# A change to a kernel

A Trainium2 kernel in raw Bass. Each change is traced through the code before it is run; then its result is given, and at the end why.

## The inputs

From the reference program:

~~~python
D_MODEL = 1024
BATCH = 1
SEQ = 512
DEPTH = 1
GDN_HEADS = 8
GDN_DK = 128
GDN_DV = 128
GDN_CONV = 4
CHUNK = 64
SC_WIDTH = D_MODEL
SC_CONV = 3
D_FF_RAW = (8 * D_MODEL + 2) // 3
D_FF = (D_FF_RAW + 255) // 256 * 256
EPS = 1e-6
N_MOD = 6
QK_W = GDN_HEADS * GDN_DK
V_W = GDN_HEADS * GDN_DV
QKV_W = 2 * QK_W + V_W
Q_OFF = 0
K_OFF = Q_OFF + QK_W
V_OFF = K_OFF + QK_W
Z_OFF = V_OFF + V_W
A_OFF = Z_OFF + V_W
BETA_OFF = A_OFF + GDN_HEADS
SCB_OFF = BETA_OFF + GDN_HEADS
SCC_OFF = SCB_OFF + SC_WIDTH
SCX_OFF = SCC_OFF + SC_WIDTH
GA_OFF = SCX_OFF + SC_WIDTH
GB_OFF = GA_OFF + D_MODEL
IN_COLS = GB_OFF + D_MODEL
DEPTH_2 = 2
N_MIXERS = 4
NORM_EPS = 1e-6
ROPE_THETA = 10000.0
HEAD_DIM = 64
NEG_INF = -1e30
POOL_WINDOWS = (2, 4, 8, 16)
POOL_GROUP = D_MODEL // len(POOL_WINDOWS)
DIFF_HEADS = D_MODEL // (2 * HEAD_DIM)
DIFF_SUBLN_EPS = 1e-5
Q_BLOCK = 128
LRU_WIDTH = D_MODEL
LRU_BLOCKS = D_MODEL // HEAD_DIM
LRU_BLOCK_DIM = LRU_WIDTH // LRU_BLOCKS
LRU_CONV = 4
def setup_inputs(seed=0):
    out = dict(first_inputs(seed))
    for name, value in second_inputs(seed + 1).items():
        if name != "x":
            out[name + "_2"] = value
    return out
def setup_inputs(seed=0):
    import zlib
    import numpy as np
    out = dict(_drawn_inputs(seed))
    spreads = {}
    factors = {'norm1_w': 6.455,
     'gdn_norm_w': 64.0,
     'norm2_w': 64.0,
     'diff_lam_q1_2': 4.619,
     'diff_lam_k1_2': 3.298,
     'diff_lam_k2_2': 2.911,
     'ffn_conv_b_2': 4.737,
     'gdn_a_log': 3.138}
    for name, (base, spread) in spreads.items():
        noise = np.random.default_rng([zlib.crc32(name.encode()), seed]).standard_normal(out[name].shape)
        drawn = base * np.exp(spread * noise) if base else spread * noise
        out[name] = jnp.asarray(drawn.astype(out[name].dtype))
    for name, factor in factors.items():
        out[name] = (out[name] * factor).astype(out[name].dtype)
    return out
~~~

## The kernel

This version passes the check below. Parts that the changes do not touch are left out, as marked.

~~~python
from contextlib import ExitStack
import numpy as np
import concourse.bass as bass
from concourse import mybir
F32, F32R, I32 = mybir.dt.float32, mybir.dt.float32r, mybir.dt.int32
ALU = mybir.AluOpType
ACT = mybir.ActivationFunctionType
AX_X = mybir.AxisListType.X
MULT, ADD, SUB = ALU.mult, ALU.add, ALU.subtract
P = 128
T = 512
D = 1024
# ... lines 13 to 17 left out
UPS = KF // 2
# ... lines 19 to 21 left out
LEVELS = 6
# ... lines 23 to 32 left out
V_CONV, V_SCONV, V_GNW, V_SUB = 128, 224, 248, 249
# ... lines 34 to 45 left out
S_KB, S_KBEG, S_KDEC, S_G = 52, 56, 60, 64
# ... lines 47 to 50 left out
def constants():
# ... lines 52 to 63 left out
    masks = np.zeros((P, LEVELS, P), np.float32)
    for n in range(LEVELS):
# ... lines 66 to 81 left out
    def __init__(self, n0, step=0, i=0):
        self.n0, self.step, self.i = n0, step, i
        self.slot, self.raw = n0 % RING, n0 % 2
        self.before = n0 + step * i
        self.loads = n0 // 2 + (step // 2) * i
    def ahead(self):
        return Tile(self.n0 + RING, self.step, self.i)
# ... lines 89 to 93 left out
    def out(self, j, i):
        b = self.banks[j]
        loop = self.banks.count(b) * i if self.times > 1 else 0
        return b, self.base[b] + self.banks[:j].count(b) + loop
    def after_first(self):
        base = [n + self.banks.count(b) for b, n in enumerate(self.base)]
        return Stage(self.tile0 + self.tiles, self.tiles, base, self.banks, self.times - 1)
class Stream:
    def __init__(self):
        self.tiles, self.outs = 0, [0] * 8
    def stage(self, tiles, banks, times=1):
        s = Stage(self.tiles, tiles, tuple(self.outs), tuple(banks), times)
        self.tiles += tiles * times
        for b in range(8):
            self.outs[b] += s.banks.count(b) * times
        return s
PE_STEPS = ["kv_tokens", "g_rows", "kk_qk", "kb_rows", "x_pairs", "q_tokens"]
DVE_STEPS = ["kss", "decay_arg", "g_left", "kb", "kb_decay", "lower", "u_pairs", "u0", "q_g", "qk"]
ACT_STEPS = ["k_squares", "exp_decay", "exp_g", "exp_g_rows", "exp_last", "exp_left", "x_pairs", "q_squares"]
# ... lines 113 to 123 stand in the diff
    DVE_STEPS += [f"v_new{_n}"] + ([f"state{_n}"] if _n < NC - 1 else [])
PE_STEPS += ["ada_turns", "o_turn"]
DVE_STEPS += ["o_mean", "ada_sum", "ada_f_sum", "ada", "ada_f", "o_scale", "g_col", "o_gate", "o_lo"]
HEAD_FILL = {name: 1 for name in PE_STEPS if name not in ["q_tokens"] + [f"u{_n}" for _n in range(LEVELS - 1)]}
HEAD_FILL.update(kb_rows=2, x_pairs=3, o_turn=2)
LAST_FILL = dict(HEAD_FILL, y1=2, y2=2, y3=2, y4=2, y5=2, v_new0=2, ada_turns=2)
LAST_FILL["w"] = LAST_FILL["u5"] = 1
LAST_FILL["o_turn"] = 40 - (sum(LAST_FILL.values()) - LAST_FILL["o_turn"])
LAST_FILL["tail"] = 8
assert sum(HEAD_FILL.values()) == 32 and sum(LAST_FILL.values()) == 48 and LAST_FILL["o_turn"] in (1, 2, 3)
ATT_PE = ["scores0", "scores1", "v_turn", "scores2", "scores3"] + [f"turn{_q}" for _q in range(NC)] + ["pv", "sums", "rows"]
ATT_ACT = ["exp0", "exp1", "v_hi", "exp2", "turn0", "exp3", "turn1", "turn2", "turn3", "o", "squares", "hi"]
ATT_DVE = ["max0", "neg0"]
for _n in range(NC):
    ATT_DVE += [f"max{_n + 1}", f"neg{_n + 1}"] if _n + 1 < NC else []
    ATT_DVE += ["v_lo"] if _n == 1 else []
    ATT_DVE += [f"recip{_n}", f"lam{_n}", f"second{_n}", f"a{_n}"]
    ATT_DVE += [f"turn_lo{_n - 2}"] if _n >= 2 else []
# ... lines 142 to 145 left out
def ahead_of_heads(steps):
    return 4 if steps is DVE_STEPS else 1
def step(steps, name, h):
    return len(steps) * h + (ahead_of_heads(steps) + 1 + steps.index(name))
def heads(steps, h):
    return len(steps) * h + ahead_of_heads(steps)
def last_head(name, h):
    return heads(DVE_STEPS, h) - len(DVE_STEPS[DVE_STEPS.index(name) + 1:])
def block_kernel(nc, a, out):
# ... lines 155 to 158 left out
    HEAD = stream.stage(8, [0, 1, 0, 7, 1, 0, 6, 1], H - 1)
# ... lines 160 to 189 left out
    with ctx:
# ... lines 191 to 206 left out
        masks = sb("masks", [P, LEVELS, P])
        vec = sb("vec", [P, 4 * P])
# ... lines 209 to 222 left out
        wide = place[0]
        end = nc.sbuf_usable_end // 64 * 64
        ident, ones = cst[:, C_ID:C_ID + P], cst[:, C_ONE:C_ONE + P]
        one_col = cst[:, C_ONE:C_ONE + 1]
        inv_d_col = cst[:, C_INVD:C_INVD + 1]
        x_tok = sb("x_tok", [P, NC, D], at=wide)
        pack = sb("pack", [P, 4, P], at=wide + 16384)
        ada0 = sb("ada0", [P, KD, 2 * D], at=wide + 18432)
        ada0_sum = sb("ada0_sum", [P, 2 * D], at=wide + 18432 + 65536)
        ab_f = sb("ab_f", [P, T], at=wide)
        ab = [sb(f"ab{n}", [P, NC, 2 * H], at=wide + 2048 + 256 * n) for n in range(7)]
        og_hi = sb("og_hi", [P, H, T], F32R, at=end - 65536)
        og_lo = sb("og_lo", [P, H, T], F32R, at=end - 49152)
        sc_out = sb("sc_out", [P, KD, T], at=end - 32768)
        ga_t = sb("ga_t", [P, KD, T], at=end - 16384)
# ... lines 238 to 244 stand in the diff
        assert work + 2048 * len(names) + 4096 + 3072 <= end - 65536
        sc_hi = sb("sc_hi", [P, KD, T], F32R, at=work)
        sc_lo = sb("sc_lo", [P, KD, T], F32R, at=work + 16384)
        gb_t = x
        yb = sb("yb", [P, T], at=work + 32768)
        act_hi = sb("act_hi", [P, KF, T], F32R, at=wide)
        act_lo = sb("act_lo", [P, KF, T], F32R, at=wide + 2048 * KF)
        bands = sb("bands", [P, NC, len(WINDOWS), BAND], at=wide)
        z_tok = sb("z_tok", [P, NC, D], at=wide + 9216)
        shift_z = sb("shift_z", [P, D], at=wide + 25600)
        cross, scaled_sq = tmp[:, 0], tmp[:, 1]
        names = ["swap", "rot", "v_f", "o_s", "o_n", "o_sq"]
        at = {n: sb("at_" + n, [P, T], at=wide + 2048 * j) for j, n in enumerate(names)}
        at.update({n: sb("at_" + n, [P, T], at=wide + 4096 * KF + 2048 * j) for j, n in enumerate(("cos", "sin"))})
        pos_i = sb("pos_i", [P, T], I32, at=wide + 4096 * KF + 4096)
# ... lines 260 to 271 left out
        def bank(b):
            return ps[:, b, :]
        def part_z(v, p):
            return v[:, T * p:T * p + T]
        def chunks(v):
            return v.rearrange("p (n c) -> p n c", n=NC)
        def part(v, n):
            return v[:, P * n:P * n + P]
        def spread(col):
            return col.unsqueeze(2).to_broadcast([P, NC, P])
        def every(tile128):
            return tile128.unsqueeze(1).to_broadcast([P, NC, P])
        def col4(c):
            return small[:, c:c + NC]
# ... lines 286 to 289 left out
        def col(buf, c):
            return buf[:, c:c + 1] if isinstance(c, int) else buf[:, bass.ds(c, 1)]
# ... lines 292 to 300 left out
        out_used = {b: sem(f"out_used{b}") for b in (0, 1, 5, 6, 7)}
# ... lines 302 to 313 left out
        g_pe, g_dve, g_act, g_pool = sem("g_pe"), sem("g_dve"), sem("g_act"), sem("g_pool")
        cv_act, cv_dve, sc_dve = sem("cv_act"), sem("cv_dve"), sem("sc_dve")
# ... lines 316 to 334 left out
        vectors = ((V_C, by_tile(a["c"][0])), (V_BADA, by_tile(a["b_ada"][0])), (V_BADAF, by_tile(a["b_ada_f"])),
# ... lines 336 to 338 left out
                   (V_SCONV, by_row_tile(a["sc_conv_w"][0])), (V_GNW, a["gdn_norm_w"]),
# ... lines 340 to 434 left out
        def _(pool):
            minus_half = small[:, S_HALF:S_HALF + 1].to_broadcast([P, NC])
            done = {"own": 0, "sum": 0}
            def add_square(m):
                if m == 0:
                    nc.gpsimd.tensor_tensor(sq_sum[:], x[:, m], x[:, m], MULT).then_inc(sq_done, 1)
                else:
                    pool.wait_ge(sq_done, done["sum"])
                    nc.gpsimd.tensor_tensor(sq_tmp[:], x[:, m], x[:, m], MULT).then_inc(sq_own, 1)
                    done["own"] += 1
                    pool.wait_ge(sq_own, done["own"])
                    nc.gpsimd.tensor_tensor(sq_sum[:], sq_sum[:], sq_tmp[:], ADD).then_inc(sq_done, 1)
                done["sum"] += 1
            def factor(r):
                pool.wait_ge(n_dve, r + 1)
                nc.gpsimd.tensor_tensor(col4(S_RSTD), col4(S_MS), minus_half, ALU.pow).then_inc(n_pool, 1)
# ... lines 451 to 464 left out
            def head(h, more):
                own = [42 * h + 1]
                def add(dst, a, b, op=ADD):
                    nc.gpsimd.tensor_tensor(dst, a, b, op).then_inc(ada_own, 1)
                    own[0] += 1
                    pool.wait_ge(ada_own, own[0])
                def modulation(j, half):
# ... lines 472 to 480 left out
                    elif more:
                        ada_load(h + 1, 0, half)
                modulation(0, 0)
                pool.wait_ge(g_dve, step(DVE_STEPS, "kss", h))
                nc.gpsimd.tensor_tensor(col4(S_KN), col4(S_KSS), minus_half, ALU.pow).then_inc(g_pool, 1)
                modulation(0, 1)
                pool.wait_ge(g_pe, heads(PE_STEPS, h))
                pool.wait_ge(g_dve, step(DVE_STEPS, "lower", h))
                for n in range(LEVELS):
                    if n >= 2:
                        pool.wait_ge(g_pe, step(PE_STEPS, f"y{n - 2}", h))
                    nc.gpsimd.tensor_tensor(chunks(low_part[n % 2][:]), chunks(gd["low"][:]), every(masks[:, n]), MULT)\
# ... lines 493 to 495 left out
                for n in range(LEVELS + 1, 12):
                    modulation(n // 2, n % 2)
                pool.sem_inc(g_pool, 1)
                pool.wait_ge(g_dve, step(DVE_STEPS, "o_mean", h))
                nc.gpsimd.tensor_tensor(col4(S_ON), col4(S_OMS), minus_half, ALU.pow).then_inc(g_pool, 1)
                pool.wait_ge(g_pe, step(PE_STEPS, "ada_turns", h))
# ... lines 502 to 520 left out
            nc.gpsimd.tensor_tensor(col4(S_POOL), col4(S_MS), minus_half, ALU.pow).then_inc(pl_rstd, 1)
# ... lines 522 to 524 left out
            def att_head(h):
                pool.wait_ge(t_dve, step(ATT_DVE, "mean", h))
                nc.gpsimd.tensor_tensor(col4(S_ON), col4(S_OMS), minus_half, ALU.pow).then_inc(t_pool, 1)
# ... lines 528 to 533 left out
        def _(act):
# ... lines 535 to 546 left out
            def weighted(m):
                b, before = DOWN[0].out(m % 4, m // 4)
                act.wait_ge(out_used[b], before + 1)
                nc.scalar.activation(h_hi[:, m], x[:, m], ACT.Copy, scale=col(wsc[:, W_GAIN], m)).then_inc(pl_hi, 1)
                if m >= 3:
                    act.wait_ge(pl_scaled, m - 2)
                nc.scalar.activation(tmp[:, 2 + m % 2] if m else scaled_sq, x[:, m], ACT.Square,
                                     scale=col(wsc[:, 2], m)).then_inc(pl_sq, 1)
            def shifted(m):
                act.wait_ge(n_t, m + 1)
                nc.scalar.activation(x[:, m], tmp[:, 2 + m % 2], ACT.Identity, bias=col(mod, SHF + m)).then_inc(n_ht, 1)
# ... lines 558 to 561 left out
            def unnormed_hi(r, gain, m):
                nc.scalar.activation(h_hi[:, m], x[:, m], ACT.Copy, scale=col(vec, gain + m)).then_inc(n_hi, 1)
# ... lines 564 to 574 left out
            def final_weighted(m):
# ... lines 576 to 579 left out
                nc.scalar.activation(tmp[:, m % 4], x[:, m], ACT.Copy, scale=col(vec, V_FIN + m)).then_inc(fin_x, 1)
# ... lines 581 to 597 left out
            nc.scalar.activation(cact[:, 0], vec[:, V_C:V_C + KD], ACT.Tanh, scale=0.5).then_inc(pro_act, 1)
# ... lines 599 to 611 left out
            shifted_hi(N_MIX, lambda m: col(mod, SH1 + m))
# ... lines 613 to 620 left out
            def conv_tap(stage, t, i, n, hh):
                b, before = stage.out(t, i)
                act.wait_ge(tile_done, stage.tile(t, i).before + 1)
                nc.scalar.activation(conv_bufs[n][:], bank(b), ACT.Copy, scale=col(vec, hh + (V_CONV + 72 + 8 * n)))\
                  .then_inc(cv_act, 1)
            def conv_tanh(stage, t, i, n, hh):
                b, before = stage.out(t, i)
                act.wait_ge(out_used[b], before + 1)
                if not (isinstance(hh, int) and hh == 0 and n == 0):
                    act.wait_ge(cv_dve, 10 * hh + 3 * n)
                nc.scalar.activation(gd["th"][:], conv_bufs[n][:], ACT.Tanh, scale=0.5).then_inc(cv_act, 1)
            def z_tile(stage, t, i, hh):
# ... lines 633 to 635 left out
                act.wait_ge(cv_dve, 10 * hh + 9)
                nc.scalar.activation(gd["th"][:], bank(b), ACT.Tanh, scale=0.5).then_inc(out_used[b], 1)
            conv_bufs = [gd[n] for n in ("q_s", "k_s", "v_s")]
            conv_tap(QKVZ, 0, 0, 0, 0)
# ... lines 640 to 643 left out
            conv_tap(QKVZ, 1, 0, 1, 0)
            conv_tanh(QKVZ, 1, 0, 1, 0)
            split(QKVZ.tile(1, 0).ahead())
            conv_tap(QKVZ, 2, 0, 2, 0)
# ... lines 648 to 650 left out
            act.sem_inc(g_act, 1)
# ... lines 652 to 658 left out
            def head(stage, i, h):
                more = stage is HEAD
                def ahead(t):
                    split(stage.tile(t, i).ahead())
                def after_pe(name):
                    act.wait_ge(g_pe, step(PE_STEPS, name, h))
                def after_dve(name):
                    act.wait_ge(g_dve, step(DVE_STEPS, name, h))
                def first_gate():
                    b, before = next_tile(stage, 3, i)
                    nc.scalar.activation(dyn(ga_t, h), bank(b), ACT.Tanh, scale=0.5).then_inc(out_used[b], 1)
                after_pe("kv_tokens")
                for n in range(NC):
                    k_sq = nc.scalar.activation(part(gd["y_t"], n), part(bank(2), n), ACT.Square,
                                                accum_out=small[:, S_KSQ + n:S_KSQ + n + 1])
                k_sq.then_inc(g_act, 1)
                after_dve("decay_arg")
                nc.scalar.activation(gd["dec"][:], gd["dec"][:], ACT.Exp).then_inc(g_act, 1)
                nc.scalar.activation(col4(S_EG), head_cols(g_tok, h), ACT.Exp).then_inc(g_act, 1)
                after_dve("g_left")
                nc.scalar.activation(gd["y_t"][:], bank(4), ACT.Exp).then_inc(g_act, 1)
                nc.scalar.activation(col4(S_ELAST), chunks(bank(4))[:, :, P - 1], ACT.Exp).then_inc(g_act, 1)
                nc.scalar.activation(col4(S_ELEFT), col4(S_LEFT), ACT.Exp).then_inc(g_act, 1)
                ahead(0)
                b, before = stage.out(0, i)
                act.wait_ge(tile_done, stage.tile(0, i).before + 1)
                nc.scalar.activation(gd["cc"][:], bank(b), ACT.Copy).then_inc(out_used[b], 1)
                after_pe("x_pairs")
                nc.scalar.activation(gd["x_t"][:], bank(4), ACT.Copy).then_inc(g_act, 1)
                after_pe("q_tokens")
                for n in range(NC):
# ... lines 690 to 714 stand in the diff
                    if not more and n == 2:
                        first_gate()
                    if not more and n >= 4:
                        second_gate(n - 4)
                after_pe("w")
                nc.scalar.activation(gd["x_t"][:], bank(7), ACT.Copy).then_inc(g_act, 1)
                if more:
                    ahead(5)
                else:
                    second_gate(2)
                    second_gate(3)
                for n in range(NC):
                    after_pe(f"o{n}")
                    nc.scalar.activation(part(gd["q_sq"], n), part(bank(O_BANK[n]), n), ACT.Square,
                                         accum_out=small[:, S_OSQ + n:S_OSQ + n + 1]).then_inc(g_act, 1)
                if more:
# ... lines 731 to 736 left out
                after_dve("o_gate")
                nc.scalar.activation(dyn(og_hi, h), gd["low_d"][:], ACT.Copy).then_inc(g_act, 1)
                if more:
                    ahead(7)
                    act.wait_ge(sc_dve, 3 * h + 3)
# ... lines 742 to 748 left out
            act.wait_ge(g_dve, heads(DVE_STEPS, H))
# ... lines 750 to 769 left out
            def feed_forward(f):
                base = 0 if f == 0 else 2 * UPS + 4 * UPS * (f - 1)
                own = 4 * UPS * (f - 1)
                with act.Fori(0, UPS) as i:
                    for j in range(2):
# ... lines 775 to 777 left out
                        else:
# ... lines 779 to 781 left out
                            nc.scalar.activation(tmp[:, 2 + j], tmp[:, j], ACT.Identity,
                                                 bias=col(vec, 2 * i + (V_FCB + KF * (f - 1) + j)),
                                                 scale=col(vec, 2 * i + (V_FCW[f - 1] + KF + j))).then_inc(f_act, 1)
                            act.wait_ge(f_dve, 4 * i + (own + 2 * j + 2))
# ... lines 786 to 813 left out
            shifted_hi(N_FFN, lambda m: col(mod, SH2 + m))
# ... lines 815 to 850 left out
            def att_head(stage, h, nxt):
# ... lines 852 to 863 left out
                def turned(q):
                    after_pe(f"turn{q}")
                    nc.scalar.activation(at_hi[:, :, P * q:P * q + P], chunks(bank(6 + q % 2)), ACT.Copy).then_inc(t_act, 1)
# ... lines 867 to 921 left out
        def _(dve):
# ... lines 923 to 939 left out
            def unnormed_lo(r, gain, m):
                dve.wait_ge(n_hi, split_base(r) + m + 1)
                nc.vector.scalar_tensor_tensor(h_lo[:, m], x[:, m], col(vec, gain + m), h_hi[:, m].bitcast(F32), MULT, SUB)\
# ... lines 943 to 959 left out
            def mean_squares(r):
                dve.wait_ge(n_pe, 2 * r + 1)
                nc.vector.tensor_scalar(col4(S_MS), bank(2)[:, 0:NC], EPS, None, ADD).then_inc(n_dve, 1)
# ... lines 963 to 987 left out
            for n, rows_in in enumerate(PACK_ROWS):
                copied = nc.vector.tensor_copy(vec[:, P * n:P * n + rows_in], bank(KD - 1)[:, P * n:P * n + rows_in])
# ... lines 990 to 992 left out
            nc.vector.tensor_scalar(small[:, S_GNW:S_GNW + 1], vec[:, V_GNW:V_GNW + 1], 0.5, None, MULT)
            nc.vector.tensor_scalar(small[:, S_SUB:S_SUB + 1], vec[:, V_SUB:V_SUB + 1], 1.0 - LAM_INIT, None, MULT)
# ... lines 995 to 997 left out
            nc.vector.scalar_tensor_tensor(cact[:, 1], cact[:, 0], 1.0, vec[:, V_C:V_C + KD], ADD, MULT).then_inc(pro_dve, 1)
# ... lines 999 to 1006 left out
            for k in range(KD):
# ... lines 1008 to 1014 left out
                if k == 3:
                    dve.wait_ge(x_sq, 1)
                    nc.vector.tensor_scalar(col4(S_MS), col4(S_SQX), 1.0 / D, EPS, MULT, ADD).then_inc(n_dve, 1)
            split(Tile(2))
            dve.wait_ge(pro_pe, 10)
            nc.vector.tensor_tensor(mod[:, 0:16], bank(1)[:, 0:16], vec[:, V_BADA:V_BADA + 16], ADD).then_inc(pro_dve, 1)
            dve.wait_ge(pro_dve, 6)
            nc.vector.scalar_tensor_tensor(wsc[:, 0], mod[:, SC1:SC1 + KD], 1.0, vec[:, V_N1:V_N1 + KD], ADD, MULT)\
              .then_inc(mod_ready, 1)
            dve.wait_ge(mod_ready, 1)
            normed_shift(N_MIX, lambda m: col(wsc[:, 0], m), lambda m: col(mod, SH1 + m))
            split(Tile(3))
            dve.wait_ge(ab_in, 32)
            dve.wait_ge(tile_done, AB.tile(0, 0).before + 1)
            b, before = AB.out(0, 0)
            nc.vector.tensor_scalar(ab_f[0:2 * H], bank(b)[0:2 * H], small[0:2 * H, S_DT:S_DT + 1], None, ADD)\
              .then_inc(out_used[b], 1)
            v, e, s2, s3, s4, s5, s6 = [buf[:] for buf in ab]
            links = [0]
            def link(ins):
# ... lines 1035 to 1045 stand in the diff
                                                   col(vec, hh + (V_CONV + 24 * (3 - d) + 8 * n)), buf[:, d:T], MULT, ADD)\
                      .then_inc(*((cv_dve, 1) if d < 3 else (out_used[b], 1)))
            def conv_silu(n, hh):
                dve.wait_ge(cv_act, 7 * hh + 2 * n + 2)
                nc.vector.scalar_tensor_tensor(conv_bufs[n][:], gd["th"][:], 1.0, conv_bufs[n][:], ADD, MULT).then_inc(cv_dve, 1)
            def z_silu(stage, t, i, hh):
                b, before = stage.out(t, i)
                dve.wait_ge(cv_act, 7 * hh + 7)
                dve.wait_ge(out_used[b], before + 1)
                nc.vector.scalar_tensor_tensor(gd["z_g"][:], gd["th"][:], 1.0, gd["z_g"][:], ADD, MULT).then_inc(cv_dve, 1)
            conv_bufs = [gd[n] for n in ("q_s", "k_s", "v_s")]
            conv_taps(QKVZ, 0, 0, 0, 0)
            dve.wait_ge(ab_pe, 1)
            link(nc.vector.tensor_copy(v, bank(2)[:, 0:2 * H * NC].rearrange("p (n c) -> p n c", n=NC)))
            split(AB.tile(0, 0).ahead())
            conv_silu(0, 0)
# ... lines 1062 to 1076 left out
            conv_taps(QKVZ, 1, 0, 1, 0)
            split(QKVZ.tile(0, 0).ahead())
            conv_silu(1, 0)
# ... lines 1080 to 1085 left out
            link(nc.vector.tensor_tensor(b_tok[:], s3, s4, MULT))
            link(nc.vector.tensor_scalar(bh_tok[:], b_tok[:], 0.5, None, MULT))
            conv_taps(QKVZ, 2, 0, 2, 0)
            dve.wait_ge(ab_pe, 2)
            link(nc.vector.tensor_copy(g_tok[:], bank(3)[:, 0:2 * H * NC].rearrange("p (n c) -> p n c", n=NC)))
            assert links[0] == AB_LINKS
            nc.vector.tensor_copy(col4(S_G), head_cols(g_tok, 0)).then_inc(g_dve, 1)
            dve.wait_ge(g_dve, 1)
            dve.sem_inc(g_dve, ahead_of_heads(DVE_STEPS) - 1)
            conv_silu(2, 0)
            split(QKVZ.tile(1, 0).ahead())
            split(QKVZ.tile(2, 0).ahead())
            z_silu(QKVZ, 3, 0, 0)
            split(QKVZ.tile(3, 0).ahead())
            def head(stage, i, h):
                more = stage is HEAD
# ... lines 1102 to 1118 stand in the diff
                                                       MULT, ADD).then_inc(sc_dve, 1)
                def short_gate():
                    b, before = stage.out(scb, i)
                    dve.wait_ge(tile_done, stage.tile(scb, i).before + 1)
                    dve.wait_ge(sc_dve, 3 * h + 3)
                    nc.vector.tensor_tensor(dyn(sc_out, h), gd["cc"][:], bank(b), MULT).then_inc(out_used[b], 1)
                def after_pe(name):
                    dve.wait_ge(g_pe, step(PE_STEPS, name, h))
                def after_act(name):
                    dve.wait_ge(g_act, step(ACT_STEPS, name, h))
                def own(name):
                    dve.wait_ge(g_dve, step(DVE_STEPS, name, h))
                g_col = head_cols(g_tok, h)
                after_act("k_squares")
                nc.vector.tensor_scalar(col4(S_KSS), col4(S_KSQ), 4 * EPS, None, ADD).then_inc(g_dve, 1)
                after_pe("g_rows")
                for n in range(NC):
                    arg = nc.vector.scalar_tensor_tensor(part(gd["dec"], n), part(bank(4), n), col(g_tok[:, n], h),
                                                         cst[:, C_LOW:C_LOW + P], SUB, ALU.min)
                arg.then_inc(g_dve, 1)
                nc.vector.tensor_tensor(col4(S_LEFT), chunks(bank(4))[:, :, P - 1], g_col, SUB).then_inc(g_dve, 1)
                dve.wait_ge(g_pool, step(POOL_STEPS, "k_norm", h))
                nc.vector.scalar_tensor_tensor(col4(S_KB), col4(S_KN), -1.0, head_cols(b_tok, h + H), MULT, MULT)\
# ... lines 1142 to 1144 left out
                nc.vector.tensor_tensor(gd["low_d"][:], gd["dec"][:], bank(7), MULT).then_inc(g_dve, 1)
                own("kb_decay")
# ... lines 1147 to 1150 left out
                own("lower")
                nc.vector.tensor_tensor(chunks(gd["u_t"][:]), chunks(gd["low"][:]), every(cst[:, C_L1:C_L1 + P]), MULT)\
                  .then_inc(g_dve, 1)
                own("u_pairs")
                nc.vector.tensor_tensor(chunks(gd["u_t"][:]), chunks(gd["u_t"][:]), every(ident), ADD).then_inc(g_dve, 1)
                after_act("exp_g_rows")
                nc.vector.tensor_tensor(gd["q_g"][:], gd["q_s"][:], gd["y_t"][:], MULT).then_inc(g_dve, 1)
                for n in range(NC):
                    qk = nc.vector.scalar_tensor_tensor(part(gd["qk_t"], n), part(bank(6), n), small[:, S_KN + n:S_KN + n + 1],
                                                        part(gd["dec"], n), MULT, MULT)
                qk.then_inc(g_dve, 1)
                ahead(0)
                for n in range(LEVELS):
                    after_pe(f"y{n}")
                    if n == 0:
                        own("q_g")
                    nc.vector.tensor_tensor(chunks(gd["y_t"][:]), chunks(bank(4)), every(ident), ADD).then_inc(g_dve, 1)
                    if n == 1:
                        after_act("q_squares")
                        nc.vector.tensor_scalar(col4(S_QSQ), col4(S_QSQ), P * EPS * 4 * EPS, None, ADD).then_inc(g_dve, 1)
                    if n == 0:
                        after_act("exp_g")
# ... lines 1173 to 1189 stand in the diff
                        ahead(4)
                    if n == LEVELS - 1:
                        break
                    after_pe(f"x{n}")
                    nc.vector.tensor_copy(gd["x_t"][:], bank(5)).then_inc(g_dve, 1)
                    if n == 0:
                        after_act("exp_left")
                        for c in range(NC):
# ... lines 1198 to 1225 stand in the diff
                            nc.vector.tensor_copy(state[:], part(bank(4), 0)).then_inc(g_dve, 1)
# ... lines 1227 to 1235 stand in the diff
                nc.vector.scalar_tensor_tensor(col4(S_OMS), col4(S_OSQ), 1.0 / P, col4(S_QSQ), MULT, ADD).then_inc(g_dve, 1)
                after_pe("ada_turns")
                nc.vector.tensor_reduce(small[:, S_ADA:S_ADA + 4], chunks(bank(2)), AX_X, ADD).then_inc(g_dve, 1)
                nc.vector.tensor_reduce(small[:, S_ADA + 4:S_ADA + 6], chunks(bank(4))[:, 0:2], AX_X, ADD).then_inc(g_dve, 1)
                own("ada_sum")
                nc.vector.tensor_tensor(mod[:, bass.ds(4 * h + 16, 4)], small[:, S_ADA:S_ADA + 4],
                                        vec[:, bass.ds(4 * h + (V_BADA + 16), 4)], ADD).then_inc(g_dve, 1)
                own("ada_f_sum")
                nc.vector.tensor_tensor(mod[:, bass.ds(2 * h + 48, 2)], small[:, S_ADA + 4:S_ADA + 6],
                                        vec[:, bass.ds(2 * h + V_BADAF, 2)], ADD).then_inc(g_dve, 1)
                dve.wait_ge(g_pool, step(POOL_STEPS, "o_norm", h))
                for n in (0, 1):
                    o_n = nc.vector.tensor_tensor(chunks(gd["low"][:])[:, n::2], chunks(bank(O_BANK[n]))[:, n::2],
                                                  spread(col4(S_ON))[:, n::2], MULT)
                o_n.then_inc(g_dve, 1)
                nc.vector.tensor_copy(col4(S_G), head_cols(g_tok, h + 1 if more else h)).then_inc(g_dve, 1)
                if more:
                    ahead(6)
                dve.wait_ge(cv_dve, 10 * h + 10)
# ... lines 1255 to 1258 left out
                if more:
# ... lines 1260 to 1267 left out
            dve.wait_ge(g_dve, heads(DVE_STEPS, H))
            nc.vector.scalar_tensor_tensor(wsc[:, 1], mod[:, SC2:SC2 + KD], 1.0, vec[:, V_N2:V_N2 + KD], ADD, MULT)
            nc.vector.scalar_tensor_tensor(wsc[:, 2], mod[:, SCF:SCF + KD], 1.0, vec[:, V_NF:V_NF + KD], ADD, MULT)
# ... lines 1271 to 1273 left out
            nc.vector.tensor_tensor(wsc[:, W_GAIN], wsc[:, 2], vec[:, V_MIX:V_MIX + KD], MULT)
            nc.vector.scalar_tensor_tensor(wsc[:, W_CROSS], wsc[:, 2], 2.0, shift, MULT, MULT)
            nc.vector.tensor_tensor(wsc[:, W_SQ], shift, shift, MULT)
            nc.vector.tensor_tensor(wsc[:, W_SHIFT], shift, vec[:, V_MIX:V_MIX + KD], MULT).then_inc(mod_ready, 1)
# ... lines 1278 to 1301 left out
            for n in range(KD):
# ... lines 1303 to 1307 left out
                nc.vector.scalar_tensor_tensor(x[:, n], bank(b), col(mod, G1 + n), x[:, n], MULT, ADD).then_inc(out_used[b], 1)
# ... lines 1309 to 1325 left out
            def feed_forward(f):
                base = 0 if f == 0 else 2 * UPS + 4 * UPS * (f - 1)
                own = 4 * UPS * (f - 1)
                with dve.Fori(0, UPS) as i:
                    for j in range(2):
# ... lines 1331 to 1335 left out
                        else:
# ... lines 1337 to 1343 left out
                            nc.vector.scalar_tensor_tensor(g[:, 1:T], gs[:, 0:T - 1], col(vec, 2 * i + (V_FCW[f - 1] + j)),
                                                           g[:, 1:T], MULT, ADD).then_inc(f_dve, 1)
                            dve.wait_ge(f_dve, 4 * i + (own + 2 * j + 1))
                            nc.vector.scalar_tensor_tensor(g[:, 0:T - 1], gs[:, 1:T],
                                                           col(vec, 2 * i + (V_FCW[f - 1] + 2 * KF + j)),
# ... lines 1349 to 1365 left out
                def down():
                    for n in range(KD):
# ... lines 1368 to 1373 left out
                        if f == 0:
                            nc.vector.scalar_tensor_tensor(x[:, n], bank(b), col(mod, G2 + n), x[:, n], MULT, ADD)\
# ... lines 1376 to 1384 left out
                def weighted(m, b, before):
                    dve.wait_ge(out_used[b], before + 1)
                    if m:
                        dve.wait_ge(pl_cross, m)
                        nc.vector.scalar_tensor_tensor(cross, x[:, m], col(wsc[:, W_CROSS], m), cross, MULT, ADD).then_inc(pl_cross, 1)
                    else:
                        nc.vector.tensor_scalar(cross, x[:, m], col(wsc[:, W_CROSS], m), None, MULT).then_inc(pl_cross, 1)
# ... lines 1392 to 1394 left out
                def weighted_lo(m):
                    dve.wait_ge(pl_hi, m + 1)
                    nc.vector.scalar_tensor_tensor(h_lo[:, m], x[:, m], col(wsc[:, W_GAIN], m), h_hi[:, m].bitcast(F32), MULT, SUB)\
# ... lines 1398 to 1406 left out
            normed_shift(N_FFN, lambda m: col(wsc[:, 1], m), lambda m: col(mod, SH2 + m), WO.tile(3, 1).ahead())
# ... lines 1408 to 1419 left out
            def outer(m):
                if m >= 2:
                    dve.wait_ge(n_ht, scaled_base(N_OUT1) + m - 1)
                nc.vector.scalar_tensor_tensor(tmp[:, 2 + m % 2], x[:, m], col(wsc[:, 2], m), bank(3), MULT, MULT).then_inc(n_t, 1)
# ... lines 1424 to 1430 left out
            own = [0]
            def link(ins):
                ins.then_inc(pl_own, 1)
                own[0] += 1
                dve.wait_ge(pl_own, own[0])
            ms = col4(S_MS)
            link(nc.vector.tensor_tensor(ms, bank(2)[:, 8:8 + NC], col4(S_RSTD), MULT))
            link(nc.vector.tensor_tensor(ms, ms, bank(2)[:, 16:16 + NC], ADD))
            link(nc.vector.tensor_tensor(ms, ms, col4(S_RSTD), MULT))
# ... lines 1440 to 1455 left out
            def pooled_in(m):
# ... lines 1457 to 1459 left out
                nc.vector.scalar_tensor_tensor(x[:, m], bank(b), vec[:, V_PSC + m:V_PSC + m + 1], x[:, m], MULT, ADD)\
# ... lines 1461 to 1500 left out
            def att_head(stage, h, nxt):
# ... lines 1502 to 1508 left out
                def own(name):
                    dve.wait_ge(t_dve, step(ATT_DVE, name, h))
                def maxima(q):
# ... lines 1512 to 1515 left out
                    own(f"max{q}")
                    nc.vector.tensor_scalar(small[:, S_NEG + s:S_NEG + s + 2], small[:, S_MAX + s:S_MAX + s + 2], -0.125, None,
                                            MULT).then_inc(t_dve, 1)
                def turn_lo(q):
                    dve.wait_ge(t_act, step(ATT_ACT, f"turn{q}", h))
                    nc.vector.tensor_tensor(at_lo[:, :, P * q:P * q + P], chunks(bank(6 + q % 2)),
                                            at_hi[:, :, P * q:P * q + P].bitcast(F32), SUB).then_inc(t_dve, 1)
                maxima(0)
                for q in range(NC):
# ... lines 1525 to 1532 left out
                    own(f"recip{q}")
                    nc.vector.tensor_tensor(small[:, S_L + s:S_L + s + 1], small[:, S_REC + s + 1:S_REC + s + 2],
                                            small[:, S_LAM:S_LAM + 1], MULT).then_inc(t_dve, 1)
                    own(f"lam{q}")
                    nc.vector.tensor_scalar(pr[:, 1], pr[:, 1], small[:, S_L + s:S_L + s + 1], None, MULT).then_inc(t_dve, 1)
                    own(f"second{q}")
# ... lines 1539 to 1565 left out
                nc.vector.tensor_scalar(col4(S_OMS), bank(7)[:, 0:NC], SUBLN_EPS, None, ADD).then_inc(t_dve, 1)
# ... lines 1567 to 1603 left out
        def _(pe):
# ... lines 1605 to 1724 left out
            pe.sem_inc(g_pe, 1)
            product(QKVZ, 3, 0, h_hi, h_lo)
            def head(stage, i, h, fills):
                q_s, k_s, v_s, x_t, y_t, u_t = [gd[n] for n in ("q_s", "k_s", "v_s", "x_t", "y_t", "u_t")]
                filled = [0]
                def fill(name):
                    for _ in range(fills.get(name, 0)):
                        t, q = divmod(filled[0], 4)
                        quarter(stage, t, t, i, q)
                        filled[0] += 1
                def after_dve(name):
                    pe.wait_ge(g_dve, step(DVE_STEPS, name, h))
                def after_act(name):
                    pe.wait_ge(g_act, step(ACT_STEPS, name, h))
                def by_chunk(b, lhs, rhs, turned=False):
                    for n in range(NC):
                        if turned:
                            ins = turn(part(bank(b), n), part(lhs, n))
                        else:
                            ins = nc.tensor.matmul(part(bank(b), n), part(lhs, n), part(rhs, n), start=True, stop=True)
                    return ins
                fill("kv_tokens")
                pe.wait_ge(cv_dve, 10 * h + 9)
                pe.wait_ge(g_dve, last_head("o_scale", h))
                by_chunk(2, k_s, None, True)
                by_chunk(3, v_s, None, True).then_inc(g_pe, 1)
                fill("g_rows")
                pe.wait_ge(g_dve, last_head("g_col", h))
                rows_of(4, S_G).then_inc(g_pe, 1)
                fill("kk_qk")
                pe.wait_ge(g_dve, last_head("o_gate", h))
                by_chunk(5, k_s, k_s)
                by_chunk(6, k_s, q_s).then_inc(g_pe, 1)
                fill("kb_rows")
                after_dve("kb")
                rows_of(7, S_KB).then_inc(g_pe, 1)
                fill("x_pairs")
                after_dve("u0")
                after_act("exp_last")
                by_chunk(4, u_t, None, True).then_inc(g_pe, 1)
                by_chunk(7, q_s, None, True).then_inc(g_pe, 1)
                for n in range(LEVELS):
                    fill(f"y{n}")
                    pe.wait_ge(g_pool, step(POOL_STEPS, f"mask{n}", h))
                    if n:
                        after_dve(f"x{n - 1}")
# ... lines 1771 to 1785 stand in the diff
                    b, before = stage.out(3, i)
                    pe.wait_ge(out_used[b], before + 1)
                by_chunk(7, gd["k_beg"], u_t).then_inc(g_pe, 1)
                for n in range(NC):
                    fill(f"v_new{n}")
                    v_new = nc.tensor.matmul(part(bank(2), n), part(u_t, n), part(gd["v_b"], n), start=True, stop=n == 0)
                    if n:
                        after_act("w")
                        after_dve(f"state{n - 1}")
                        v_new = nc.tensor.matmul(part(bank(2), n), part(x_t, n), state[:], start=False, stop=True)
                    v_new.then_inc(g_pe, 1)
                    fill(f"o{n}")
                    after_dve(f"v_new{n}")
                    if n >= 2:
                        after_act(f"o_squares{n - 2}")
                    if n:
                        nc.tensor.matmul(part(bank(O_BANK[n]), n), part(gd["q_g"], n), state[:], start=True, stop=False)
                    o = nc.tensor.matmul(part(bank(O_BANK[n]), n), part(gd["qk_t"], n), part(y_t, n), start=n == 0, stop=True)
                    if n < NC - 1:
                        o = nc.tensor.matmul(part(bank(4), 0), part(gd["k_dec"], n), part(y_t, n), start=True, stop=True)
                    o.then_inc(g_pe, 1)
                fill("ada_turns")
# ... lines 1808 to 1810 left out
                t.then_inc(g_pe, 1)
                fill("o_turn")
# ... lines 1813 to 1815 left out
                after_dve("o_scale")
                by_chunk(7, gd["low"], None, True).then_inc(g_pe, 1)
                fill("tail")
# ... lines 1819 to 1822 left out
            pe.wait_ge(g_dve, heads(DVE_STEPS, H))
# ... lines 1824 to 1957 left out
            def att_head(stage, h, nxt):
                filled = [0]
                def fill(name):
                    for _ in range((ATT_FILL if nxt else ATT_LAST).get(name, 0)):
                        if nxt:
                            t, q = divmod(filled[0], 4)
                            quarter(stage, t, t, 0, q)
                        else:
                            projection(*divmod(filled[0], H - 1))
                        filled[0] += 1
                pe.wait_ge(rp_dve, roped(2 * h + 2))
                for q in range(NC):
# ... lines 1970 to 1981 left out
                    fill(f"scores{q}")
                for q in range(NC):
# ... lines 1984 to 1988 left out
                    fill(f"turn{q}")
# ... lines 1990 to 1995 left out
                fill("pv")
# ... lines 1997 to 2000 left out
                fill("sums")
                pe.wait_ge(t_pool, h + 1)
                rows_of(6, S_ON).then_inc(t_pe, 1)
                fill("rows")
# ... lines 2005 to 2022 left out
    arrays.update(const_tile=tile, const_masks=masks, const_bands=bands)
# ... lines 2024 to 2029 left out
~~~

## The check

Each version is built for the chip and then run in the instruction-level simulator with its race detector on. The run must end, and the outputs must be finite and agree with the reference within bounds. A version can fail by a data race, a semaphore race, a deadlock, NaN or inf, wrong values, a read of memory that it has not written, or a refusal by the build. The simulator fills memory that was never written with NaN and refuses most reads of bytes that still belong to an earlier tile.

## Change 1, to the kernel above

~~~diff
--- before.py
+++ after.py
@@ -113,11 +113,11 @@
 POOL_STEPS = ["k_norm"] + [f"mask{_n}" for _n in range(LEVELS)] + ["ada", "o_norm"]
 for _n in range(LEVELS):
     _x = [f"x{_n}"] if _n < LEVELS - 1 else []
-    PE_STEPS += [f"y{_n}"] + _x + [f"u{_n}"]
+    PE_STEPS += [f"y{_n}"] + ([f"u{_n - 1}"] if _n else []) + _x
     ACT_STEPS += [f"u{_n}"]
-    DVE_STEPS += [f"y{_n}"] + (["kbeg_scale", "v_beta", "k_beg"] if _n == 0 else ["q_sum"] if _n == 1 else []) + _x
-    DVE_STEPS += ["k_dec"] if _n == 0 else []
-PE_STEPS += ["w"]
+    DVE_STEPS += [f"y{_n}"] + (["kbeg_scale", "v_beta"] if _n == 0 else ["q_sum"] if _n == 1 else []) + _x
+    DVE_STEPS += ["k_dec"] if _n == 0 else ["k_beg"] if _n == 3 else []
+PE_STEPS += [f"u{LEVELS - 1}", "w"]
 ACT_STEPS += ["w"] + [f"o_squares{_n}" for _n in range(NC)] + ["o_hi"]
 for _n in range(NC):
     PE_STEPS += [f"v_new{_n}", f"o{_n}"]
@@ -238,7 +238,7 @@
         names = ["q_s", "k_s", "v_s", "z_g", "th", "cc", "dec", "low_d", "low", "qk_t", "q_g", "u_t", "x_t",
                  "y_t", "k_beg", "k_dec", "v_b", "q_sq", "dia"]
         gd = {n: sb("gd_" + n, [P, T], at=work + 2048 * j) for j, n in enumerate(names)}
-        gd["cx"] = gd["th"]
+        gd["cx"] = gd["dec"]
         low_part = (gd["low_d"], gd["dia"])
         ada_w = sb("ada_w", [P, 2, KD // 2, P], at=work + 2048 * len(names))
         ada_s = sb("ada_s", [P, 6, P], at=work + 2048 * len(names) + 4096)
@@ -690,25 +690,22 @@
                     q_sq = nc.scalar.activation(part(gd["q_sq"], n), part(bank(7), n), ACT.Square, scale=(P * EPS) ** 0.5,
                                                 accum_out=small[:, S_QSQ + n:S_QSQ + n + 1])
                 q_sq.then_inc(g_act, 1)
+                if more:
+                    after_dve("q_g")
+                    conv_tap(stage, 1, i, 0, h + 1)
                 for n in range(LEVELS):
                     after_pe(f"u{n}")
                     nc.scalar.activation(gd["u_t"][:], bank(6), ACT.Copy).then_inc(g_act, 1)
-                    if more and n == 0:
-                        after_dve("q_g")
-                        conv_tap(stage, 1, i, 0, h + 1)
-                        ahead(1)
+                    if more and n in (0, 2, 4):
+                        ahead(n // 2 + 1)
                     if more and n == 1:
                         conv_tanh(stage, 1, i, 0, h + 1)
                         conv_tap(stage, 2, i, 1, h + 1)
-                        ahead(2)
-                    if more and n == 2:
+                    if more and n == 3:
                         conv_tanh(stage, 2, i, 1, h + 1)
-                    if more and n == 3:
                         conv_tap(stage, 3, i, 2, h + 1)
-                        ahead(3)
-                    if more and n == 4:
+                    if more and n == LEVELS - 1:
                         conv_tanh(stage, 3, i, 2, h + 1)
-                    if more and n == LEVELS - 1:
                         ahead(4)
                     if not more and n <= 1:
                         ahead(n + 1)
@@ -1035,11 +1032,11 @@
                 ins.then_inc(ab_dve, 1)
                 links[0] += 1
                 dve.wait_ge(ab_dve, links[0])
-            def conv_taps(stage, t, i, n, hh):
+            def conv_taps(stage, t, i, n, hh, taps=(1, 2, 3)):
                 b, before = stage.out(t, i)
                 buf = conv_bufs[n]
                 dve.wait_ge(cv_act, 7 * hh + 2 * n + 1)
-                for d in (1, 2, 3):
+                for d in taps:
                     if d > 1:
                         dve.wait_ge(cv_dve, 10 * hh + 3 * n + d - 1)
                     nc.vector.scalar_tensor_tensor(buf[:, d:T], bank(b)[:, 0:T - d],
@@ -1102,17 +1099,19 @@
                 scx, scb = (4, 5) if more else (1, 2)
                 def ahead(t):
                     split(stage.tile(t, i).ahead())
-                def short_conv():
+                def short_in():
                     b0, before0 = stage.out(0, i)
                     b, before = stage.out(scx, i)
-                    dve.wait_ge(cv_dve, 10 * h + (19 if more else 10))
                     dve.wait_ge(out_used[b0], before0 + 1)
                     dve.wait_ge(tile_done, stage.tile(scx, i).before + 1)
                     nc.vector.tensor_tensor(gd["cx"][:], gd["cc"][:], bank(b), MULT).then_inc(out_used[b], 1)
-                    dve.wait_ge(out_used[b], before + 1)
-                    nc.vector.tensor_scalar(gd["cc"][:], gd["cx"][:], col(vec, h + (V_SCONV + 16)), None, MULT)\
-                      .then_inc(sc_dve, 1)
-                    for d in (1, 2):
+                def short_tap(d):
+                    b, before = stage.out(scx, i)
+                    if d == 0:
+                        dve.wait_ge(out_used[b], before + 1)
+                        nc.vector.tensor_scalar(gd["cc"][:], gd["cx"][:], col(vec, h + (V_SCONV + 16)), None, MULT)\
+                          .then_inc(sc_dve, 1)
+                    else:
                         dve.wait_ge(sc_dve, 3 * h + d)
                         nc.vector.scalar_tensor_tensor(gd["cc"][:, d:T], gd["cx"][:, 0:T - d],
                                                        col(vec, h + (V_SCONV + 8 * (2 - d))), gd["cc"][:, d:T],
@@ -1173,17 +1172,18 @@
                         nc.vector.tensor_tensor(col4(S_KBEG), col4(S_KB), col4(S_EG), MULT).then_inc(g_dve, 1)
                         nc.vector.tensor_tensor(chunks(gd["v_b"][:]), chunks(bank(3)), spread(head_cols(bh_tok, h + H)), MULT)\
                           .then_inc(g_dve, 1)
-                        own("kbeg_scale")
-                        nc.vector.tensor_tensor(chunks(gd["k_beg"][:]), chunks(bank(2)), spread(col4(S_KBEG)), MULT)\
-                          .then_inc(g_dve, 1)
                     if more and n == 1:
-                        conv_taps(stage, 1, i, 0, h + 1)
+                        conv_taps(stage, 1, i, 0, h + 1, (1,))
                     if more and n == 2:
-                        conv_silu(0, h + 1)
+                        ahead(1)
                     if more and n == 3:
+                        conv_taps(stage, 2, i, 1, h + 1, (2,))
+                    if more and n == 4:
                         ahead(2)
-                    if more and n == 4:
-                        conv_taps(stage, 3, i, 2, h + 1)
+                    if more and n == LEVELS - 1:
+                        conv_taps(stage, 3, i, 2, h + 1, (2, 3))
+                        short_in()
+                        conv_silu(2, h + 1)
                     if not more and n == 1:
                         ahead(1)
                     if not more and n == LEVELS - 1:
@@ -1198,28 +1198,39 @@
                             k_dec = nc.vector.scalar_tensor_tensor(part(gd["k_dec"], c), part(bank(2), c), small[:, S_KN + c:S_KN + c + 1],
                                                                    small[:, S_ELEFT + c:S_ELEFT + c + 1].to_broadcast([P, P]), MULT, MULT)
                         k_dec.then_inc(g_dve, 1)
+                    if n == 3:
+                        own("kbeg_scale")
+                        nc.vector.tensor_tensor(chunks(gd["k_beg"][:]), chunks(bank(2)), spread(col4(S_KBEG)), MULT)\
+                          .then_inc(g_dve, 1)
                     if more and n == 1:
-                        ahead(1)
+                        conv_taps(stage, 1, i, 0, h + 1, (2, 3))
                     if more and n == 2:
-                        conv_taps(stage, 2, i, 1, h + 1)
+                        conv_silu(0, h + 1)
+                        conv_taps(stage, 2, i, 1, h + 1, (1,))
                     if more and n == 3:
+                        conv_taps(stage, 2, i, 1, h + 1, (3,))
+                    if more and n == 4:
                         conv_silu(1, h + 1)
-                    if more and n == 4:
-                        ahead(3)
+                        conv_taps(stage, 3, i, 2, h + 1, (1,))
                     if not more and n == 0:
-                        short_conv()
+                        short_in()
+                        for d in (0, 1, 2):
+                            short_tap(d)
                     if not more and n == 1:
                         short_gate()
                     if not more and n in (2, 3):
                         ahead(n)
-                if more:
-                    conv_silu(2, h + 1)
-                    short_conv()
                 for n in range(NC):
                     after_pe(f"v_new{n}")
                     nc.vector.tensor_copy(part(gd["y_t"], n), part(bank(2), n)).then_inc(g_dve, 1)
                     if more and n == 0:
+                        ahead(3)
+                    if more and n == 1:
+                        short_tap(2)
+                    if more and n == 2:
                         ahead(4)
+                    if more and n == 3:
+                        ahead(5)
                     if n < NC - 1:
                         after_pe(f"o{n}")
                         if n == 0:
@@ -1227,9 +1238,11 @@
                         else:
                             nc.vector.scalar_tensor_tensor(state[:], state[:], small[:, S_ELAST + n:S_ELAST + n + 1],
                                                            part(bank(4), 0), MULT, ADD).then_inc(g_dve, 1)
+                    if more and n == 0:
+                        short_tap(0)
+                        short_tap(1)
                     if more and n == 1:
                         short_gate()
-                        ahead(5)
                     if not more and n < 3:
                         ahead(5 + n)
                 after_act(f"o_squares{NC - 1}")
@@ -1771,15 +1784,16 @@
                     else:
                         after_act("x_pairs")
                     by_chunk(4, low_part[n % 2], x_t).then_inc(g_pe, 1)
-                    fill(f"x{n}")
-                    if n == LEVELS - 1:
-                        fill(f"u{n}")
+                    if n:
+                        by_chunk(6, x_t, None, True).then_inc(g_pe, 1)
+                    fill(f"x{n}" if n < LEVELS - 1 else f"u{n}")
                     after_dve(f"y{n}")
                     if n:
                         after_act(f"u{n - 1}")
                     if n < LEVELS - 1:
                         by_chunk(5, u_t, y_t).then_inc(g_pe, 1)
-                    by_chunk(6, y_t, u_t).then_inc(g_pe, 1)
+                    else:
+                        by_chunk(6, y_t, u_t).then_inc(g_pe, 1)
                 fill("w")
                 after_act(f"u{LEVELS - 1}")
                 if stage is HEAD:
~~~

### Trace

1. The hunks in order.
- Step lists: PE order becomes y0, x0, y1, u0, x1, …, y5, u4, u5, w. DVE's `k_beg` moves to just after `x3`.
- `gd["cx"]` moves from `th` to `dec`.
- ACT: the conv 0 tap goes before the level loop. Tanhs and `ahead` calls are respread (`cv_act`, `out_used`, `tile_done`).
- DVE: `conv_taps` takes `taps`. `short_conv` splits into `short_in` and `short_tap(d)`, losing the wait on `cv_dve`.
- DVE levels: taps, silus, `k_beg` and `ahead` calls move (banks 0, 1, 2, 7).
- DVE chunk loop: short taps and `ahead(3..5)` are placed there.
- PE: u0..u4 become transposes of `x_t` into bank 6; u5 stays a product.

2. Do emitted increments match the names? PE: at n=0, y0 and x0. At n=1, y1, then `by_chunk(6, x_t, None, True)` as u0, then x1. At n=5, y5, u4, then the `else` gives u5, and w follows. This equals the list. DVE: y0, kbeg_scale, v_beta, x0, k_dec; y1, q_sum, x1; y2, x2; y3, x3, k_beg; y4, x4; y5. The code emits `k_beg` after the `x_t` copy at n=3, so it matches. ACT's `g_act` order is unchanged, because the conv tap increments only `cv_act`.

3. Is the value the same? A matmul gives lhsT.T @ rhs. So x_n = u_t.T @ y_t, and the old u_n = y_t.T @ u_t = x_n.T. At n+1 `x_t` holds x_n, and its per-chunk turn is u_n. `turn` already serves `u_t` and `k_s`, F32 tiles of the same shape, so the operands are legal. For u5, `after_act("u4")` precedes the product, so it reads the current u_t.

4. Can the bank 6 turn overrun a reader? At n=1 the earlier reader is DVE's `qk`. PE has waited `after_dve("x0")`, and x0 comes after qk. At n=2 the earlier reader is ACT's u0 copy; PE waited `after_act("u0")` before x1. At n=5, u5 overwrites u4's bank only after `after_act("u4")`.

What of `u_t` and `x_t`? ACT overwrites `u_t` with u_n after PE's u_n, which follows x_n on PE, and the Trainium skill's TensorE page has matmuls complete in program order. DVE's x1 copy into `x_t` waits for PE x1, which follows y1 and u0, the readers. At w, ACT writes `x_t` after PE w, later than every turn.

5. `k_beg` late: does w see it, and is bank 2 still k? PE reaches w after `after_dve("y5")`, and k_beg's increment precedes y5's on the DVE queue. The first overwrite of bank 2 is `v_new0`, after w. `own("kbeg_scale")` guards its scalar. The same wait serves the last head.

6. Fill positions, with one quarter per filled name except `kb_rows` (2), `x_pairs` (3) and `o_turn` (2): tiles 0 and 1 end at x_pairs; tile 2 spans y0, x0, y1, x1; tile 3 spans y2..x3; tile 4 spans y4, x4, y5, u5; tile 5 spans w, v_new0, o0, v_new1; tile 6 spans o1..v_new3; tile 7 the rest. The new fill line keeps these, since `HEAD_FILL` never held u0..u4. Banks are 0,1,0,7,1,0,6,1. Tile 3 enters bank 7 at y2, after `after_act("u0")`, which on ACT follows q_squares, the last reader of q tokens there.

7. `cv_dve` with base c=10(h+1). n=1: conv 0 d1 gives c+1; d2 waits c+1 and gives c+2; d3 waits c+2 and raises `out_used`. n=2: silu 0 gives c+3, conv 1 d1 gives c+4. n=3: d2 gives c+5, d3 waits c+5. n=4: silu 1 gives c+6, conv 2 d1 gives c+7. n=5: d2 gives c+8, d3, and silu 2 gives c+9. ACT's `cv_act` order is tap0, tanh0, tap1, tanh1, tap2, tanh2, each matching 7hh+2n+1 or +2. tanh1 waits c+3 and tanh2 waits c+6, so `th` is never overwritten before its silu.

8. Overwritten conv buffers: `q_s` is written early, but ACT has waited for q_tokens on PE and `after_dve("q_g")`; kk_qk is earlier on PE. `k_s` and `v_s` were last read by PE at kk_qk and kv_tokens.

9. Could these waits form a cycle? conv 0 tap needs q_g, which needs exp_g_rows, earlier on ACT. tanh0 (after u1) needs DVE d3 at n=1, after x1; PE sends x1 before y2 and u1. silu 0 (after x2) needs tanh0; PE sends u1 before x2. tanh1 (after u3) needs d3 after x3, which PE's y4 already implies. silu 1 needs tanh1, which needs u3, sent before x4. conv 2 d2 and d3 need tap2 on ACT, after u3. `short_in` needs tile 4, whose last quarter is issued before PE's `after_dve("y5")`. silu 2 needs tanh2 after u5; u5 needs y5 and ACT's u4, and ACT's `ahead(3)` comes between u4 and u5's copy. PE w then needs bank 7's `out_used`, raised by d3 before `short_in`. No ring closes.

10. Weight tiles: the lines of `split` and of the loads are left out; from `Tile`, two raw buffers alternate, and a ring of four fits QKVZ feeding HEAD. ACT `ahead(3)` then depends on DVE `ahead(1)` (after y2), `ahead(4)` on DVE `ahead(2)` (after y4), and `ahead(5)` on DVE `ahead(3)` (after v_new0). DVE's v_new0 needs only PE work that precedes ACT's `ahead(5)`. Tile 5 ends at fill v_new1, placed ahead of `after_act("w")`. Tile 7's weights, `ahead(3)`, are needed at o3, well after. DVE `ahead(4)` and `ahead(5)` come after ACT's hi halves. No blocking appears.

11. Is `dec` free for `cx`? Its readers are low_d and `qk` on DVE. By `short_in`, DVE has passed PE x0, which waited `y0`, later than qk, so qk has completed. In the last head `short_in` stands after x0 also. The next writer is next head's `decay_arg`; `short_gate` waited `sc_dve` 3h+3, so all taps had finished. The dropped `cv_dve` wait protected `th`, which `cx` no longer occupies.

12. Short conv data: `short_in` waits `out_used` of tile 0 (cc written) and `tile_done`. `short_tap(0)` waits `out_used[b]` before+1, so `cx` has landed and `cc` has been read. Tap 1 waits 3h+1, tap 2 3h+2, the gate 3h+3. Order: taps 0 and 1 at n=0, tap 2 and gate at n=1. The gate's tile 5 in bank 0 is done by v_new1. Tile 7 in bank 1 comes after `short_in` frees it. Later, `sc_hi` covers `dec`, but only after the heads end.

13. Weighing: no count, bank or buffer disagrees. The riskiest new access is the transpose into bank 6 ahead of the `after_dve(y)` wait, closed by `after_act(f"u{n - 1}")` one level earlier and by `after_dve("x0")` at first. The remaining risk lies in the unseen `split` and LAST lines. A pass is forecast.

Verdict before the run: it passes the check (chance of passing: 87 in 100).

### Result

The version passed the check. It also gave the right result on a Trainium2 chip.

## Why change 1 passed

A near version failed with a data race:

~~~text
RaceCondition: Single-core race (core 0)
WRITE(gd_q_s_87) without proper synchronization with prior op READ(gd_q_s_87) which is PE instruction #266, but this WRITE is only synchronized with PE instructions through #265.
Prior Instruction I-6184 :  PE Matmult out=[dt.float32@ps_set+3584:[[4096, 128], [1, 128]]] in=[dt.float32@cst_55_set:[[648, 128], [1, 128]], dt.float32@gd_q_s_87_set:[[512, 128], [1, 128]]] start_tensor_calc=True stop_tensor_calc=True is_transpose=True tile_size=(128, 128) tile_position=(0, 0) 
[cut]
~~~

From that version to this one:

~~~diff
--- before.py
+++ after.py
@@ -686,8 +686,4 @@
                 after_pe("x_pairs")
                 nc.scalar.activation(gd["x_t"][:], bank(4), ACT.Copy).then_inc(g_act, 1)
-                if more:
-                    after_dve("q_g")
-                    act.wait_ge(g_act, step(ACT_STEPS, "x_pairs", h))
-                    conv_tap(stage, 1, i, 0, h + 1)
                 after_pe("q_tokens")
                 for n in range(NC):
@@ -695,4 +691,7 @@
                                                 accum_out=small[:, S_QSQ + n:S_QSQ + n + 1])
                 q_sq.then_inc(g_act, 1)
+                if more:
+                    after_dve("q_g")
+                    conv_tap(stage, 1, i, 0, h + 1)
                 for n in range(LEVELS):
                     after_pe(f"u{n}")
~~~

The place most easily broken is the early write of `q_s`. Change 1 moves `conv_tap(stage, 1, i, 0, h + 1)`, ACT's write of the next head's conv into `q_s`, ahead of the level loop. PE still reads the old `q_s` in `by_chunk(7, q_s, None, True)`, the q_tokens turns.

In the passing version ACT runs `after_pe("q_tokens")`, then the squares, then `after_dve("q_g")`, then the tap. The PE wait covers the turns; the DVE wait covers the product that reads `q_s`. Before the change the tap stood behind `after_pe("u0")`, and u0 follows q_tokens on PE.

The near version placed the tap before `after_pe("q_tokens")`. Its message names the pair: WRITE of `gd_q_s_87` against PE instruction #266, a transpose at `ps_set+3584`. With 512 fp32 per bank, 3584 is bank 7, chunk 0: the first q_tokens turn. ACT was covered only through #265, likely the last x_pairs turn. Its extra `act.wait_ge(g_act, ...)` waits on ACT's own step and adds no order with q_tokens.

The rule, from the message and code: a write needs a wait that covers the last reader on another engine. The Trainium skill likewise has engines synchronise only through semaphores.

The trace in hindsight. The forecast was right. Step 8 decided it: "ACT has waited for q_tokens on PE" is exactly the order the near version lacked.

One step has a false statement. Step 11: "Its readers are low_d and qk on DVE"; ACT's in-place `nc.scalar.activation(gd["dec"][:], gd["dec"][:], ACT.Exp)` also reads `dec`. The conclusion stands, since DVE waits for that Exp before low_d, and so before `short_in`.

The counts recheck: fills total 32 with tiles 0 to 7 as listed, and `cv_dve` runs c+1 to c+9. Step 10 rested on the left-out `split` and load lines, with a guessed ring of four; the pass settles that no blocking arises there. Step 13 ranked the bank 6 turn as riskiest, although the near fault lay at step 8's place.

To carry over. When a change moves a buffer's next write earlier on one engine, list every reader on the other engines and check that the waits already executed at the new place cover the last of them.
